# A change to a kernel

A Trainium2 kernel in raw Bass. Each change is traced through the code before it is run; then its result is given, and at the end why.

## The inputs

From the reference program:

~~~python
D_MODEL = 1024
BATCH = 1
SEQ = 512
DEPTH = 1
CHUNK = 64
Q_BLOCK = 128
EPS = 1e-6
SB_HEADS = 8
SB_HEAD_DIM = 64
SB_WIDTH = SB_HEADS * SB_HEAD_DIM
MLA_HEADS = 8
MLA_NOPE_DIM = 64
MLA_ROPE_DIM = 32
MLA_V_DIM = 64
MLA_Q_LORA = 384
MLA_KV_LORA = 256
MLA_QK_DIM = MLA_NOPE_DIM + MLA_ROPE_DIM
MLA_WIDTH = MLA_HEADS * MLA_V_DIM
ROPE_THETA = 10000.0
N_BRANCH = 2
IN_SPLIT_SIZES = (SB_WIDTH, SB_WIDTH, SB_WIDTH, SB_WIDTH,
                  MLA_Q_LORA, MLA_KV_LORA, MLA_ROPE_DIM, MLA_WIDTH,
                  N_BRANCH * D_MODEL)
IN_COLS = sum(IN_SPLIT_SIZES)
DEPTH_2 = 2
N_MIXERS = 2
N_HEADS = 16
HEAD_DIM = D_MODEL // N_HEADS
CONV_WIDTH = 3
D_FF = 4 * D_MODEL
PLE_DIM = 256
N_ATTN = (DEPTH_2 + 1) // 2
N_CONV = DEPTH_2 // 2
RMS_EPS = 1e-6
NEG_INF = -1e30
_drawn_inputs = setup_inputs
def setup_inputs(seed=0):
    out = dict(first_inputs(seed))
    for name, value in second_inputs(seed + 1).items():
        if name != "x":
            out[name + "_2"] = value
    return out
def setup_inputs(seed=0):
    import zlib
    import numpy as np
    out = dict(_drawn_inputs(seed))
    spreads = {}
    factors = {'norm_in_g': 8.0, 'b_gate': 5.283, 'q_norm_g': 8.0, 'kv_norm_g': 8.0, 'norm_f_g': 4.138}
    for name, (base, spread) in spreads.items():
        noise = np.random.default_rng([zlib.crc32(name.encode()), seed]).standard_normal(out[name].shape)
        drawn = base * np.exp(spread * noise) if base else spread * noise
        out[name] = __import__('jax').numpy.asarray(drawn.astype(out[name].dtype))
    for name, factor in factors.items():
        out[name] = (out[name] * factor).astype(out[name].dtype)
    return out
~~~

## The kernel

This version passes the check below. Parts that the changes do not touch are left out, as marked.

~~~python
from contextlib import ExitStack
import concourse.bass as bass
import numpy as np
from concourse import mybir
F32 = mybir.dt.float32
F32R = mybir.dt.float32r
BF16 = mybir.dt.bfloat16
ALU = mybir.AluOpType
ACT = mybir.ActivationFunctionType
AX = mybir.AxisListType.X
P = 128
S = 512
D = 1024
KT = D // P
# ... lines 15 to 161 left out
    def add(self, name, k=1):
        self.n[name] = self.n.get(name, 0) + k
        return self.n[name]
    def __getitem__(self, name):
        return self.n.get(name, 0)
def hybrid_block_kernel(nc, ins, out):
# ... lines 168 to 170 left out
    with ctx:
# ... lines 172 to 208 left out
        sq = sb("sq", [P, 2, S])
# ... lines 210 to 252 left out
        stash_saved = sem("stash_saved")
# ... lines 254 to 278 left out
        x_sum_hi = sem("x_sum_hi")
        x_sum_ready = sem("x_sum_ready")
# ... lines 281 to 356 left out
        PE_MLA = "z0 g0 z1 g1 z2 t0 z3 t1 z4 g2 t2 z5 t3 z6 g3 v0 t4 z7 g4 t5 t6 g5 t7 g6 g7 v1"
        ACT_MLA = "e0 e1 y1 p0 e2 p1 w0 e3 p2 p3 s2 w1 e4 e5 p4 y2 e6 p5 e7 p6 r0 p7 s3 r1"
        DVE_MLA = "m0 m1 m2 m3 p0 p1 p2 m4 p3 m5 c0 c1 c2 y1 m6 p4 c3 m7 p5 s2 p6 g0 p7 y2 x0 x1 s3 g1"
        PE_FOX = "z0 g0 z1 g1 z2 t0 t1 z3 g2 z4 t2 g3 z5 t3 g4 z6 t4 t5 z7 v0 g5 t6 t7 g6 g7 v1"
        ACT_FOX = "w0 y0 e0 e1 w1 p0 e2 s2 p1 e3 p2 p3 e4 e5 y1 e6 s3 p4 p5 e7 r0 p6 p7 r1"
        DVE_FOX = "m0 m1 c0 m2 c1 p0 m3 s2 p1 m4 m5 p2 p3 y0 m6 c2 m7 c3 y1 p4 p5 g0 p6 p7 x0 x1 s3 g1"
        PE_NEAR = "z0 z1 z2 g0 g1 t0 t1 z3 g2 z4 t2 z5 g3 t3 z6 g4 t4 t5 v0 g5 z7 g6 g7 t6 t7 a0 v1"
        ACT_NEAR = "y0 e0 e1 p0 p1 e2 w0 w1 e3 p2 p3 e4 e5 e6 o0 o1 p4 p5 y1 r0 e7 p6 p7 s2 r1"
        DVE_NEAR = "m0 m1 m2 m3 p0 y0 c0 c1 p1 p2 m4 m5 p3 m6 c2 c3 o0 o1 p4 y1 m7 p5 g0 x0 x1 p6 p7 s2"
        PE_LAST = "z0 z1 z2 g1 t0 z3 t1 g2 t2 t3 z4 z5 z6 g3 t4 z7 g4 v0 t5 g5 t6 t7 g6 v1"
        ACT_LAST = "e0 s1 p0 e1 y0 e2 o2 e3 p1 o3 w0 p2 y1 o4 p3 e4 o5 w1 e5 o6 e6 e7 p4 p5 r0 p6 p7 r1"
        DVE_LAST = "m0 m1 m2 h1 p0 m3 s1 o2 y0 p1 o3 c0 p2 m4 o4 y1 p3 o5 m5 c1 m6 m7 c2 c3 p4 p5 o6 g0 p6 p7 g1"
        ACT_MLA_LAST = "e0 e1 y1 p0 e2 p1 w0 e3 p2 p3 w1 e4 e5 p4 o0 e6 p5 o1 e7 p6 r0 p7 o2 r1"
        DVE_MLA_LAST = "m0 m1 m2 m3 p0 p1 p2 m4 p3 m5 c0 c1 c2 y1 m6 p4 c3 m7 p5 o0 p6 g0 o1 p7 x0 x1 o2 g1"
        EARLY_OUT = {"mla": 3, "fox": 7}
        PE_FIRST = {kind: "g0 z0 z1" + order[len("z0 g0 z1"):] for kind, order in (("mla", PE_MLA), ("fox", PE_FOX))}
# ... lines 373 to 408 left out
        def sum_inverse(hh):
            return sq[hh * HD:(hh + 1) * HD, 0, :]
# ... lines 411 to 426 left out
        OPERAND = ("b11", "b21", "t1", "t3", "b22", "t2", "t4")
        HID_ORDER = {"b11": 1, "b21": 2, "b22": 2, "t1": 3, "t3": 4, "t2": 5, "t4": 5}
# ... lines 429 to 460 left out
        def hidden(c, what, hl, pair):
            if what == "t1":
                return hidden_t1(hl, pair)
            if what == "t3":
                return hidden_t3(c, hl, pair)
            if what in ("t2", "t4"):
                return hidden_t24(hl, pair)[:, ("t2", "t4").index(what), :]
            return hidden_blocks({"b11": 0, "b21": 2, "b22": 3}[what], hl, pair, 1)[:, 0, :]
# ... lines 469 to 512 left out
            number = product_up_number(layer, c, u)
            return up_copied(layer, c, u) if g == 0 else (up_mixed, 4 * number + (0, 1, 3, 4)[g])
        def up_bank_read(layer, c, b, before=4):
            for u in reversed(range(before)):
                if b in UP_BANKS[c][u]:
                    return up_read(layer, c, u, UP_BANKS[c][u].index(b))
            if b < PRODUCTS:
                return product_read(layer, c - 1, 1, b)
            if c == 1:
                return tile_read, tab.tile[tab.first[f"mlp{layer}"] + 8]
            return up_bank_read(layer, c - 1, b)
        def x_sum(what, hl, kp):
            if what == "t4":
                return head_qk[:, 2 * hl + kp // 2, TOKENS[kp % 2]]
            home = e_sums[:, kp, :] if what == "t3" else x_sums[:, kp + (KT // 2 if what == "t2" else 0), :]
            return home[:, TOKENS[hl]]
        def x_sum_made(what, kp):
            if what == "t4":
                return head_qk_sums[:, 2 + kp // 2, TOKENS[kp % 2]]
            return wt({"t1": X, "t2": X + KT // 2, "t3": 0}[what] + kp)[:, TOKENS[1]]
        def x_first_sums(kp):
            both = work[:, X * S:(X + KT) * S].rearrange("p (a k n) -> p a k n", a=2, n=S)
            return both[:, :, kp, TOKENS[1]]
        UP_OPERAND = ("b11", "b21", "t2", "t1", "t3", "b22", "t4")
        UP_HOME = ((0, 0), (1, 0), (1, 1), (2, 0), (2, 1), (3, 0), (3, 1))
        def up_operand(what, hl, kp):
            if what[0] == "t":
                return x_sum(what, hl, kp)
            return act_a[:, hl, kp + (KT // 2 if what[1] == "2" else 0), TOKENS[0 if what[2] == "1" else 1]]
        def x_sum_count(layer, kp, parts, done_):
            return parts * (KT // 2 * layer + kp) + done_
        def copies_made(layer, c, o, i):
            before = (2 * PRODUCTS + 1 + UP_PER_LAYER) * layer
            return before + (PRODUCTS * o + i + 1 if c == 0 else 2 * PRODUCTS + UP_PER_LAYER + 1)
        def up_copied(layer, c, u):
            return prod_copied, (2 * PRODUCTS + 1) * layer + 2 * PRODUCTS + product_up_number(layer, c, u) + 1
        def adds_made(layer, c, o, i):
            before = (5 * PRODUCTS - 1) * layer
            return before + (4 * PRODUCTS + i if c == LAST else 2 * PRODUCTS * (c - 1) + PRODUCTS * o + i + 1)
        def product_read(layer, c, o, i):
            by_scalar = c == 0 or (c == LAST and i == 0)
            return (prod_copied, copies_made(layer, c, o, i)) if by_scalar else (prod_added, adds_made(layer, c, o, i))
        def up_unit_number(layer, c, u):
            return 4 * MLP_CHUNKS * layer + 4 * c + u
        ACT_THIRD = ("g14 g15 s0 b0 t0 g16 v0 g17 s1 b1 g18 t1 g19 v1 g20 o2 N6 N7 p0 p1 p2 p3 s2 b2 t2 v2 "
                     "p4 p5 p6 p7 s3 b3 p8 t3 p9 v3 p10 p11 p12 p13 ")
        ACT_MLP = ("s0 b0 t0 v0 U3 s1 b1 t1 v1 p0 p1 p2 p3 s2 b2 t2 v2 X0 p4 p5 H0 p6 p7 s3 b3 p8 t3 p9 v3 X1 p10 p11 H1 p12 p13 "
                   "X2 p14 p15 H2 a0 p16 a1 p17 X3 a2 p18 a3 p19 H3 a4 p20 a5 p21 a6 p22 p23 p24 p25 p26 "
                   "p27 a7 n0 a8 a9 n1 a10 n2 a11 a12 a13 n3",
                   ACT_THIRD + "p14 p15 p16 p17 p18 p19 p20 p21 p22 p23 p24 p25 p26 p27 i0 i1 i2 i3",
                   "i4 i5 i6 o0 N2 N3 " + ACT_THIRD + "p14 p15 p16 p17 p18 p19 p20 p21 p22 p23 p24 p25 p26 p27 n0 n1 n2 n3",
                   ACT_THIRD.replace("s2 b2", "s2 B0 b2") + "k0 c0 c1 c2 j0 q0 q1 q2 q3 n0 q4 q5 q6 q7")
# ... lines 565 to 572 stand in the diff
                   "e0 l0 c0 l1 l2 l3 c1 l4 l5 e1 l6 c2 l7 j0 n0 f0 f1 f2 f3")
        MIXES = ((5, 4, 5, 0), (1, 1, 3, 0), (0, 0, 4, 0), (6, 5, 6, 1), (1, 1, 5, 2), (2, 2, 6, 4), (3, 3, 6, 4))
        def output_tile(kind, i):
            return wt(TILES[kind]["k"] + 2 * i if kind == "mla" else TILES[kind]["q"] + i)
        UPPER = (6, 7, 4, 5)
        def out_parts(kind, hl, k):
            return act_a[:, hl, k, :] if kind == "fox" else act_b[:, hl, UPPER[k], :]
        FIRST_ORDER = "h0 u0 h1 u1 h2 h3 v1 q0 q1 w0 q2 h4 h5 q3 h6 h7 w1 q4 q5 q6 q7"
        FIRST_LO_ORDER = "l0 u0 l1 u1 e0 l2 e1 l3 v1 e2 e3 w0 l4 e4 l5 e5 l6 e6 l7 e7 w1"
        WARM = tmp[:, 0, 0:2 * P]
        FOX_ORDER = "f0 g0 h1 q0 h2 w1 q1 h3 q2 h4 q3 h5 q4 h6 q5 h7 q6 q7"
        HI_ORDER = "e0 h0 e1 e2 h1 e3 q0 h2 q1 w1 h3 q2 q3 h4 q4 h5 q5 h6 q6 h7 q7"
        HALVED = {"sb_qk": (1,), "fox_qk": (1,), "mlp0": (1,), "ple_gate0": (1,), "conv_in": (1,), "mlp1": (1,),
                  "ple_gate1": (1,)}
        CONV_ORDER = "e0 f0 g0 e1 e2 h1 e3 q0 h2 q1 w1 h3 q2 q3 h4 q4 h5 q5 h6 q6 h7 q7"
        CONV_NORM_ORDER = "f0 b0 g0 c0 f1 g1 m1 a1 m2 l1 a2 m3 l2 a3 w1 m4 l3 a4 m5 l4 a5 m6 l5 a6 m7 l6 a7 l7"
        NORM_ORDER = "m0 a0 m1 l0 a1 m2 l1 a2 m3 l2 a3 w1 m4 l3 a4 m5 l4 a5 m6 l5 a6 m7 l6 a7 l7"
        FINAL_ORDER = "f0 g0 f1 g1 m1 m2 l1 m3 l2 w1 m4 l3 m5 l4 m6 l5 m7 l6 l7"
        BOTH = 5
        FIRST_UNITS = [(u, k) for k in range(BOTH) for u in (0, 1)] + [(u, k) for u in (0, 1) for k in range(BOTH, KT)]
        SUM_BEFORE = (1, KT - 2)
        SCALED = 4
        OUT_X, OUT_E, EG = 8, X, 16
        TOKENS = (slice(0, S // 2), slice(S // 2, S))
        OUT_PIECES = [(a, slice(0, D)) for a in range(3)] + [(3, slice(a, b)) for a, b in ((0, 512), (512, 768), (768, D))]
        LAST_SQUARE = 0
        def ssum_part(hl):
            return act_b[:, hl, KT - 1, :]
        def token_sums_at(pl, half):
            return banks[(pl.bank + 3) % 4] if half else banks[7]
        def token_major(at):
            return work[:, at * S:(at + KT) * S].rearrange("p (a n) -> p a n", a=TT)
        def valid(kt):
            return slice(kt * P, S)
        STICK_PARTS = TT + 1 + TT
        STICK_SUM = (TT - 1, slice(0, 2 * P))
        SOFTPLUS_PART = (1, 2, 4, 5)
        def weights_part(r):
            return TT + 2 + r
        def stick_hi(act, A, h, r, offset):
            kt = TT - 1 - r
            act.wait_ge(A["w_exp" if offset else "masked"], 4 * h + r + 1)
            if r == 0 and offset == 0:
                act.wait_ge(A["out"], FREE + h)
            if r == 0 and offset:
                act.wait_ge(A["summed"], FREE + 4 * h + TT)
            nc.scalar.activation(act_b[:, 0, kt, valid(kt)], tmp[:, kt, valid(kt)], ACT.Copy).then_inc(A["part_hi"], 1)
        def stick_sum_hi(act, A, h):
            kt, cols = STICK_SUM
            act.wait_ge(A["rows_added"], h + 1)
            nc.scalar.activation(act_b[:, 0, kt, cols], tmp[:, kt, cols], ACT.Copy).then_inc(A["part_hi"], 1)
        @block.sync
        def _(sp):
# ... lines 626 to 678 left out
            sp.dma_start(x_stash, work[:, X * S:(X + KT) * S]).then_inc(stash_saved, 16)
# ... lines 680 to 845 left out
        def _(pe):
# ... lines 847 to 972 left out
            def statistics_of_parts():
# ... lines 974 to 977 left out
                n.add("sq", KT)
# ... lines 979 to 985 left out
            def end_statistics():
                pe.wait_ge(sq_done, n["squares"])
                nc.tensor.matmul(banks[7][:, :], ones, sq[:, (n["squares"] - 1) % 2, :], start=False, stop=True)\
# ... lines 989 to 994 left out
            def sum_over_features(tiles, summed):
                pe.wait_ge(sq_added, n.add("sq", summed))
# ... lines 997 to 1297 left out
            def mlp_up_products(layer, name, c, u):
                pl = Place(tab, name, 8 * c + u)
                number = product_unit_number(layer, c, u)
                for i in range(PRODUCTS):
# ... lines 1302 to 1305 left out
                    if UP_OPERAND[i][0] == "t":
                        pe.wait_ge(x_sum_ready, x_sum_count(layer, KT // 2 - 1, 7, 7))
# ... lines 1308 to 1311 left out
                    for kp in range(KT // 2):
                        three(mlp_bank(name, UP_BANKS[c][u][g])[:, TOKENS[half]], [w[hl][:, kp * P:kp * P + P] for hl in (0, 1)],
# ... lines 1314 to 1360 left out
            def embed_gate(layer):
# ... lines 1362 to 1396 left out
                for half in range(2):
                    pe.wait_ge(gained, KT + half)
                    turn_out(EG + KT - 1, half)
                    if half == 0:
                        pe.wait_ge(sq_added, n.add("sq", KT - 2))
# ... lines 1402 to 1408 left out
            def tokens_half(pl, half, k_tiles):
                dst = bank(pl, 1 + half)
                for k in k_tiles:
# ... lines 1412 to 1414 left out
                    three(dst[:, TOKENS[half]], [weights(pl, hl, c, c + P) for hl in (0, 1)],
                          [act_a[:, hl, k, TOKENS[half]] for hl in (0, 1)], k == 0, k == KT - 1,
# ... lines 1417 to 1424 left out
            def token_sums(half, parts, pl):
                at = token_sums_at(pl, half)
                for part in parts:
                    squares = (ssum[:, :], sq[:, 1 - LAST_SQUARE, :], sq[:, LAST_SQUARE, :])[part]
# ... lines 1429 to 1443 left out
        def _(act):
# ... lines 1445 to 1483 left out
            def square(src, k, parity):
                if not isinstance(k, int) or k >= 2:
                    act.wait_ge(sq_added, n["added"] + k - 1)
                nc.scalar.activation(sq[:, parity, :], src, ACT.Square).then_inc(sq_done, 1)
# ... lines 1488 to 1490 left out
            def norm_input(gain, order, following=None, meanwhile=None):
                base, x0 = n["in"], n["x"]
                for what, k in steps(order):
# ... lines 1494 to 1497 left out
                    elif what in "fg":
# ... lines 1499 to 1503 left out
                        nc.scalar.activation(act_a[:, 0, 0, TOKENS[half]], wt(X)[:, TOKENS[half]], ACT.Copy, scale=col(gain))\
# ... lines 1505 to 1609 left out
            def stick_pair(i, first=False, last=False):
                for hh in range(2):
# ... lines 1612 to 1657 left out
                    nc.scalar.activation(sq[0:HD, hh, :], banks[4 + hh][HD:2 * HD, :], ACT.Copy).then_inc(parts_copied, 1)
# ... lines 1659 to 1821 left out
            def mlp(layer):
                name = f"mlp{layer}"
                def hidden_square(c, u):
                    pl = Place(tab, name, 8 * c + u)
                    act.wait_ge(hid_ready, HID_PARTS * up_unit_number(layer, c, u))
                    if u in PRODUCT_UPS[c]:
# ... lines 1828 to 1830 left out
                        nc.scalar.activation(quarters[:, 0:4:3, :], in_halves(sq[:, 0, :]), ACT.Relu).then_inc(hid_square, 1)
                        act.wait_ge(up_mixed, 4 * number + 4)
                        nc.scalar.activation(quarters[:, 1:3, :], in_halves(sq[:, 1, :]), ACT.Relu).then_inc(hid_square, 1)
# ... lines 1834 to 1843 left out
                def up_copy(c, u):
# ... lines 1845 to 1847 left out
                    nc.scalar.activation(ssum[:, TOKENS[0]], mlp_bank(name, UP_BANKS[c][u][0])[:, TOKENS[0]], ACT.Copy)\
                        .then_inc(prod_copied, 1)
                def x_gain(kp):
                    if kp:
                        act.wait_ge(x_sum_ready, x_sum_count(layer, kp - 1, 7, 4))
                    for h in range(2):
                        k = kp + h * KT // 2
                        nc.scalar.activation(sq[:, h, :], wt(X + k), ACT.Copy, scale=col(G_NORM2 + 48 * layer + 16 + k))\
                            .then_inc(x_sum_hi, 1)
                def x_sums_hi(kp):
                    act.wait_ge(x_sum_ready, x_sum_count(layer, kp, 7, 4))
                    both = x_sums[:, kp:KT:KT // 2, :]
                    nc.scalar.activation(both[:, :, TOKENS[0]], x_first_sums(kp), ACT.Copy).then_inc(x_sum_hi, 1)
                    for what in ("t3", "t4"):
                        nc.scalar.activation(x_sum(what, 0, kp), x_sum_made(what, kp), ACT.Copy).then_inc(x_sum_hi, 1)
                def hidden_hi(c, u):
                    number = up_unit_number(layer, c, u)
                    act.wait_ge(hid_square, hidden_squared(layer, c, u, 0))
                    if c < LAST:
                        dst, src_ = hidden_blocks(0, 0, u, 1)[:, 0, :], tmp[:, 0, TOKENS[0]]
# ... lines 1868 to 1872 left out
                def hidden_t13_hi(c, u):
                    act.wait_ge(hid_sums, 3 * up_unit_number(layer, c, u) + 1)
                    nc.scalar.activation(hidden_t1(0, u), tmp[:, 2, TOKENS[0]], ACT.Copy).then_inc(hid_hi, 1)
                    if c == LAST:
                        act.wait_ge(mixed, len(MIXES) * (2 * layer + 1))
                    nc.scalar.activation(hidden_t3(c, 0, u), tmp[:, 2, TOKENS[1]], ACT.Copy).then_inc(hid_hi, 1)
# ... lines 1879 to 1908 left out
                def output_square(k):
# ... lines 1910 to 1915 left out
                    nc.scalar.activation(in_halves(sq[:, (n["squares"] + k) % 2, :]), mlp_out(k), ACT.Square)\
# ... lines 1917 to 1919 left out
                def keep_outside():
                    act.wait_ge(x_ready, n["x"])
                    nc.scalar.dma_start(x_stash, x_tiles).then_inc(stash_saved, 16)
                    act.wait_ge(tile_read, tab.extra[name] + 4)
                    nc.scalar.dma_start(e_stash, e_tiles).then_inc(stash_saved, 16)
                    nc.scalar.dma_start(p_stash, p_parts).then_inc(stash_saved, 16)
                def bring_back():
                    act.wait_ge(prod_done, product_done(layer, LAST, PRODUCT_UPS[LAST][-1], PRODUCTS - 1))
                    act.wait_ge(stash_saved, 16 + 48 * (layer + 1))
# ... lines 1929 to 1990 left out
            def embed_gate(layer):
                name = f"ple_gate{layer}"
                for j in range(4):
# ... lines 1994 to 2010 left out
                    def sigmoid_half(half):
                        act.wait_ge(tile_read, pl.tile + 2 + half)
                        nc.scalar.activation(tmp[:, 3, TOKENS[half]], tmp[:, 1, TOKENS[half]], ACT.Sigmoid).then_inc(gate_out, 1)
                    assert (n["squares"] + KT - 1) % 2 == LAST_SQUARE or layer == 0
                    def square_half(half):
                        act.wait_ge(gated, n.add("gated"))
                        act.wait_ge(sq_added, n["added"] + KT - 2)
                        nc.scalar.activation(sq[:, LAST_SQUARE, TOKENS[half]], wt(KT - 1)[:, TOKENS[half]], ACT.Square).then_inc(sq_done, 1)
# ... lines 2019 to 2093 left out
        def _(dve):
# ... lines 2095 to 2099 left out
            def split(pl):
# ... lines 2101 to 2103 left out
                V.tensor_tensor(wsp[:, pl.wslot, 1, :], raw[:, pl.slot, :], wsp[:, pl.wslot, 0, :].bitcast(F32),
                                ALU.subtract).then_inc(w_split, 1)
            def split_share(pl, share, begun):
# ... lines 2107 to 2111 left out
                lo = V.tensor_tensor(wsp[:, pl.wslot, 1, cols], raw[:, pl.slot, cols], wsp[:, pl.wslot, 0, cols].bitcast(F32),
                                     ALU.subtract)
                if share == 3:
                    lo.then_inc(w_split, 1)
            def split_half(name, j, half):
# ... lines 2117 to 2119 left out
                V.tensor_tensor(wsp[:, pl.wslot, 1, cols], raw[:, pl.slot, cols], wsp[:, pl.wslot, 0, cols].bitcast(F32),
                                ALU.subtract).then_inc(w_split if half else half_split, 1)
            def ahead(name, j, i=0, per=0, passes=1):
                split(Place(tab, name, j, i, per, passes, ahead=1))
            def third_after_norm(name):
# ... lines 2125 to 2132 left out
                for half in range(2):
                    dve.wait_ge(*((w_hi, pl.u + 1) if half else (third_hi, n.add("third"))))
                    cols = slice(half * UNIT // 2, (half + 1) * UNIT // 2)
                    lo = V.tensor_tensor(wsp[:, pl.wslot, 1, cols], raw[:, pl.slot, cols], wsp[:, pl.wslot, 0, cols].bitcast(F32),
                                         ALU.subtract)
# ... lines 2138 to 2145 left out
            def low(dst, src, hi, sem_, scale=None):
                if scale is None:
                    V.tensor_tensor(dst, src, hi.bitcast(F32), ALU.subtract).then_inc(sem_, 1)
                else:
                    V.scalar_tensor_tensor(out=dst, in0=src, scalar=scale, in1=hi.bitcast(F32), op0=ALU.mult,
                                           op1=ALU.subtract).then_inc(sem_, 1)
# ... lines 2152 to 2154 left out
            def head_lo(half, gain):
# ... lines 2156 to 2159 left out
                cols = TOKENS[half]
                low(act_a[:, 1, 0, cols], wt(X)[:, cols], act_a[:, 0, 0, cols], in_ready if half else head_lo_ready, col(gain))
            def add_normed(tiles_at, gain, next_gain, following):
# ... lines 2163 to 2171 left out
                def add(k):
                    dve.wait_ge(out_scaled, n["scaled"] + k + 1)
                    if k == 0 and tiles_at is None:
                        dve.wait_ge(stash_back, 16 + 48 * n.add("mlp"))
                    V.tensor_tensor(wt(X + k), banks[SCALED + k % 2][:, :], wt(X + k), ALU.add).then_inc(x_ready, 1)
                def scale_half(half):
                    cols = TOKENS[half]
# ... lines 2179 to 2181 left out
                def add_half(half):
# ... lines 2183 to 2186 left out
                    cols = TOKENS[half]
# ... lines 2188 to 2324 left out
            def gather(kind, i, hh):
# ... lines 2326 to 2336 left out
                else:
                    h = 2 * i + hh
                    both = sq[0:HD, hh, :]
# ... lines 2340 to 2347 left out
            dve.wait_ge(stash_saved, 16)
            dve.wait_ge(silu_done, 4)
            def stick_pair(i, first=False, last=False):
                for hh in range(2):
# ... lines 2352 to 2386 left out
                    if last and hh:
                        pl = Place(tab, "c_rope", 0)
                        dve.wait_ge(w_hi, pl.u + 1)
                        V.tensor_tensor(rope_cols(pl, 1), rope_raw(pl), rope_cols(pl, 0).bitcast(F32), ALU.subtract)
# ... lines 2391 to 2559 left out
            for what, k in steps(FINAL_ORDER):
# ... lines 2561 to 2568 left out
                elif what in "fg":
                    half = "fg".index(what)
                    V.scalar_tensor_tensor(out=wt(X)[:, TOKENS[half]], in0=wt(X)[:, TOKENS[half]], scalar=col(G_F),
                                           in1=banks[7][:, TOKENS[half]], op0=ALU.mult, op1=ALU.mult)\
# ... lines 2573 to 2600 left out
            V.tensor_tensor(decay_parts[32:32 + FOX_HEADS, :].bitcast(F32R), total, hi, ALU.subtract).then_inc(forget_log, 1)
# ... lines 2602 to 2643 left out
            def mlp(layer):
                name = f"mlp{layer}"
                def hidden_t13(c, u):
                    dve.wait_ge(hid_square, hidden_squared(layer, c, u, 1))
                    V.tensor_tensor(in_halves(tmp[:, 2, :]), tmp[:, 0:2, TOKENS[1]], in_halves(tmp[:, 0, :]),
                                    ALU.subtract).then_inc(hid_sums, 1)
                def hidden_t24_sums(number):
                    dve.wait_ge(hid_sums, 3 * number + 1)
                    V.tensor_tensor(tmp[:, 3, TOKENS[0]], tmp[:, 2, TOKENS[1]], tmp[:, 0, TOKENS[0]], ALU.add)\
                        .then_inc(hid_sums, 1)
                    dve.wait_ge(hid_sums, 3 * number + 2)
                    V.tensor_tensor(tmp[:, 3, TOKENS[1]], tmp[:, 1, TOKENS[0]], tmp[:, 3, TOKENS[0]], ALU.subtract)\
                        .then_inc(hid_sums, 1)
                def hidden_lo(c, u):
                    number = up_unit_number(layer, c, u)
                    dve.wait_ge(hid_hi, HID_PARTS * number + 1)
                    if c < LAST:
                        hi, lo = (hidden_blocks(0, hl, u, 1)[:, 0, :] for hl in (0, 1))
                        low(lo, tmp[:, 0, TOKENS[0]], hi, hid_ready)
# ... lines 2663 to 2666 left out
                def hidden_t13_lo(c, u):
                    number = up_unit_number(layer, c, u)
                    dve.wait_ge(hid_hi, HID_PARTS * number + 3)
                    low(hidden_t1(1, u), tmp[:, 2, TOKENS[0]], hidden_t1(0, u), hid_ready)
                    dve.wait_ge(hid_hi, HID_PARTS * number + 4)
                    low(hidden_t3(c, 1, u), tmp[:, 2, TOKENS[1]], hidden_t3(c, 0, u), hid_ready)
                def hidden_t24_lo(c, u):
                    dve.wait_ge(hid_hi, HID_PARTS * up_unit_number(layer, c, u) + 5)
                    low(hidden_t24(1, u), in_halves(tmp[:, 3, :]), hidden_t24(0, u), hid_ready)
                def weight_sums(c, j):
                    pl = Place(tab, name, 8 * c + j)
                    number = product_unit_number(layer, c, j)
                    s1, s3, s2 = (by_blocks(sums[:, k, :]) for k in range(3))
                    if number:
                        dve.wait_ge(prod_split, (PRODUCTS - 1) * number)
                    dve.wait_ge(raw_landed[pl.slot], pl.landed)
                    V.tensor_tensor(s1, weight_part(pl, j, 1, 0), weight_part(pl, j, 1, 1), ALU.add).then_inc(sum_made, 1)
                    V.tensor_tensor(s3, weight_part(pl, j, 0, 0), weight_part(pl, j, 1, 0), ALU.subtract).then_inc(sum_made, 1)
                    dve.wait_ge(sum_made, 4 * number + 1)
                    V.tensor_tensor(s2, s1, weight_part(pl, j, 0, 0), ALU.subtract).then_inc(sum_made, 1)
                def fourth_sum(c, j):
                    pl = Place(tab, name, 8 * c + j)
                    number = product_unit_number(layer, c, j)
                    dve.wait_ge(sum_made, 4 * number + 3)
                    dve.wait_ge(prod_split, (PRODUCTS - 1) * number + (4 if j < 4 else 3))
                    V.tensor_tensor(by_blocks(sums[:, 0, :]), weight_part(pl, j, 0, 1), by_blocks(sums[:, 2, :]), ALU.subtract)\
                        .then_inc(sum_made, 1)
                def product_lo(c, j, i):
                    pl = Place(tab, name, 8 * c + j)
                    if i < PRODUCTS - 1:
                        dve.wait_ge(prod_hi, (PRODUCTS - 1) * product_unit_number(layer, c, j) + i + 1)
                    else:
                        dve.wait_ge(w_hi, pl.u + 1)
                    hi, lo = (by_blocks(product_weights(pl, i, hl)) for hl in (0, 1))
                    low(lo, product_source(pl, j, i), hi, prod_split if i < PRODUCTS - 1 else w_split)
                def up_mix(c, u, step):
                    number = product_up_number(layer, c, u)
                    second, third, fourth = (mlp_bank(name, b) for b in UP_BANKS[c][u][1:])
                    if step == 0:
                        if number:
                            dve.wait_ge(hid_square, relu_done(layer, number - 1))
                        dve.wait_ge(*up_copied(layer, c, u))
                        dve.wait_ge(prod_done, product_done(layer, c, u, 2))
                        first = ssum[:, TOKENS[0]][:, None, :].to_broadcast((P, 2, S // 2))
                        V.tensor_tensor(in_halves(sq[:, 0, :]), in_halves(second[:, :]), first, ALU.add).then_inc(up_mixed, 1)
                        return
                    dve.wait_ge(up_mixed, 4 * number + step)
                    if step == 1:
                        dve.wait_ge(prod_done, product_done(layer, c, u, 4))
                        both = sq[:, 0, TOKENS[1]][:, None, :].to_broadcast((P, 2, S // 2))
                        V.tensor_tensor(in_halves(sq[:, 1, :]), in_halves(third[:, :]), both, ALU.add).then_inc(up_mixed, 1)
                    elif step == 2:
                        V.tensor_tensor(sq[:, 0, TOKENS[1]], third[:, TOKENS[0]], sq[:, 1, TOKENS[1]], ALU.add).then_inc(up_mixed, 1)
# ... lines 2720 to 2737 stand in the diff
                    low(both[:, :, TOKENS[1]], x_first_sums(kp), both[:, :, TOKENS[0]], x_sum_ready)
                    for at, what in enumerate(("t3", "t4")):
                        dve.wait_ge(x_sum_hi, x_sum_count(layer, kp, 5, 4 + at))
                        low(x_sum(what, 1, kp), x_sum_made(what, kp), x_sum(what, 0, kp), x_sum_ready)
                def unit_half_lo(pl, half):
                    if half:
                        dve.wait_ge(w_hi, pl.u + 1)
                    else:
                        dve.wait_ge(part_hi, n.add("part"))
                    cols = slice(half * UNIT // 2, (half + 1) * UNIT // 2)
                    lo = V.tensor_tensor(wsp[:, pl.wslot, 1, cols], raw[:, pl.slot, cols],
                                         wsp[:, pl.wslot, 0, cols].bitcast(F32), ALU.subtract)
                    if half:
                        lo.then_inc(w_split, 1)
                def product_out(c, at):
                    o, i = divmod(at, PRODUCTS)
                    dve.wait_ge(prod_done, products_done(layer, c, PRODUCTS * (2 * o + 1) + i))
                    acc = accumulator(o, ACC[i])
                    if c == 1:
                        dve.wait_ge(prod_copied, copies_made(layer, 0, o, i))
                    V.tensor_tensor(acc, mlp_bank(name, i)[:, :], acc, ALU.add).then_inc(prod_added, 1)
                def mix(o, k):
                    dst, a, b, after = MIXES[k]
                    if k == 0:
                        dve.wait_ge(prod_added, adds_made(layer, LAST - 1, o, PRODUCTS - 1))
                    if after:
                        dve.wait_ge(mixed, len(MIXES) * (2 * layer + 1 - o) + after)
                    V.tensor_tensor(accumulator(o, dst), accumulator(o, a), accumulator(o, b), ALU.add).then_inc(mixed, 1)
                def last_product(step):
                    i = (1, 2, 2, 3, 4, 5, 5, 6)[step]
                    dve.wait_ge(prod_done, products_done(layer, LAST, PRODUCTS + i))
                    src_ = mlp_bank(name, i)[:, :]
                    acc = [accumulator(0, slot) for slot in range(7)]
                    own = 3 * layer
                    if step == 0:
                        dve.wait_ge(kept_added, 2 * layer + 1)
                        V.tensor_tensor(acc[0], src_, acc[0], ALU.add).then_inc(prod_added, 1)
                    elif step == 1:
                        V.tensor_tensor(acc[3], src_, acc[3], ALU.add).then_inc(own_added, 1)
                    elif step == 2:
                        V.tensor_tensor(acc[1], src_, acc[1], ALU.add).then_inc(prod_added, 1)
                    elif step == 3:
                        dve.wait_ge(prod_copied, copies_made(layer, LAST, 0, 0))
                        V.tensor_tensor(acc[5], src_, acc[4], ALU.add).then_inc(prod_added, 1)
                    elif step == 4:
                        dve.wait_ge(prod_added, adds_made(layer, LAST, 0, 2))
                        V.tensor_tensor(acc[1], src_, acc[1], ALU.add).then_inc(prod_added, 1)
                    elif step == 5:
                        dve.wait_ge(prod_added, adds_made(layer, LAST, 0, 3))
                        V.tensor_tensor(acc[6], src_, acc[5], ALU.add).then_inc(own_added, 1)
                    elif step == 6:
                        dve.wait_ge(prod_added, adds_made(layer, LAST, 0, 4))
                        V.tensor_tensor(acc[1], src_, acc[1], ALU.add).then_inc(prod_added, 1)
                    else:
                        dve.wait_ge(kept_added, 2 * layer + 2)
                        V.tensor_tensor(acc[2], src_, acc[2], ALU.add).then_inc(prod_added, 1)
                def add_kept(k):
                    if k:
                        dve.wait_ge(own_added, 2 * layer + 2)
                    else:
                        dve.wait_ge(prod_copied, copies_made(layer, LAST, 0, 0))
                    slot, kept = ((0, 4), (2, 6))[k]
                    both = accumulators(0, slot)
                    addend = accumulator(0, kept)[:, None, :].to_broadcast((P, 2, S))
                    V.tensor_tensor(both, both, addend, ALU.add).then_inc(kept_added, 1)
                def last_out(m):
                    dve.wait_ge(tile_done, tab.tile[tab.first[name] + 8 * LAST + 7] + m + 1)
                    if m == 0:
                        dve.wait_ge(mixed, len(MIXES) * (2 * layer + 1))
                    out_ = mlp_out(4 + m)
                    V.tensor_tensor(out_, in_halves(last_banks(name)[m][:, :]), out_, ALU.add).then_inc(tile_read, 1)
                third_after_norm(name)
                n.add("stat")
                for c in range(MLP_CHUNKS):
                    for what, k in steps(DVE_MLP[c]):
                        if what == "U":
                            ahead(name, 8 * c + k - 1)
                        elif what == "T":
                            hidden_t13(c, k)
                        elif what == "y":
                            hidden_t24_sums(up_unit_number(layer, c, k))
                        elif what == "b":
                            hidden_lo(c, k)
                        elif what == "t":
                            hidden_t13_lo(c, k)
                        elif what == "v":
                            hidden_t24_lo(c, k)
                        elif what == "S":
                            weight_sums(c, 4 + k)
                        elif what in "GI":
                            weight_sums(c + (what == "I"), k)
                        elif what == "z":
                            fourth_sum(c, 4 + k)
                        elif what in "FK":
                            fourth_sum(c + (what == "K"), k)
                        elif what == "p":
                            product_lo(c, 4 + k // PRODUCTS, k % PRODUCTS)
                        elif what == "g":
                            product_lo(c, k // PRODUCTS, k % PRODUCTS)
                        elif what == "i":
# ... lines 2838 to 2845 stand in the diff
                            unit_half_lo(Place(tab, name, 8 * c + k // 2), k % 2)
                        elif what == "A":
                            product_out(c - 1, k)
                        elif what == "n" and c < LAST:
                            unit_half_lo(Place(tab, name, 8 * c + 8 + k // 2), k % 2)
                        elif what == "n":
                            split(Place(tab, f"ple_gate{layer}", 0))
                        elif what == "c" and k < 2:
                            unit_half_lo(Place(tab, name, 8 * LAST + 6), k)
                        elif what == "c":
                            split(Place(tab, name, 8 * LAST + 7))
                        elif what == "a":
                            product_out(c, k)
                        elif what in ("x", "m"):
                            mix(("x", "m").index(what), k)
                        elif what == "e":
                            add_kept(k)
                        elif what == "l":
                            last_product(k)
                        elif what == "f":
                            last_out(k)
                        else:
                            split_projection(f"ple_gate{layer}")
                split_half(f"ple_gate{layer}", 1, 0)
                add_normed(None, G_NORM2 + 48 * layer + 24, G_NORM2 + 48 * layer + 32, f"ple_gate{layer}")
            def embed_gate(layer):
                name = f"ple_gate{layer}"
                for j in range(4):
                    pl = Place(tab, name, j)
                    if j == 0:
                        third_after_norm(name)
                        wait_rstd()
                    elif j > 1:
                        ahead(name, j)
                    late = j == 3
                    scaled(tmp[:, 0, :], pl, 0)
                    if not late:
                        scaled(tmp[:, 1, :], pl, 1)
                    for m in range(2):
                        if late and m and layer == 1:
                            last_halves(pl)
                            return
                        if late and m:
                            scaled(tmp[:, 1, :], pl, 1)
                        dve.wait_ge(gate_out, n.add("gate"))
                        k = 2 * j + m
                        V.tensor_tensor(wt(k), wt(k), tmp[:, 2 + m, :], ALU.mult).then_inc(gated, 1)
                        if layer == 1:
                            dve.wait_ge(gated, KT + k + 1)
                            V.tensor_scalar(wt(EG + k), wt(k), col(G_NORM2 + 48 + 40 + k), None, ALU.mult).then_inc(gained, 1)
                dve.wait_ge(gated, KT * (layer + 1))
                split_half("conv_in", 1, 0)
                add_normed(0, G_NORM2 + 40, G_NORM2 + 48, "conv_in")
            def last_halves(pl):
                k = KT - 1
                def scaled_half(half):
                    cols = TOKENS[half]
                    V.tensor_tensor(tmp[:, 1, cols], done(pl, 1 + half)[:, cols], rstd[:, cols], ALU.mult).then_inc(tile_read, 1)
                def gated_half(half):
                    cols = TOKENS[half]
# ... lines 2906 to 2908 left out
                    if half:
                        V.tensor_tensor(sq[:, LAST_SQUARE, cols], wt(k)[:, cols], wt(k)[:, cols], ALU.mult).then_inc(sq_done, 1)
# ... lines 2911 to 2981 left out
        def _(pool):
            n = Steps()
            def sum_squares(tiles, last=0):
# ... lines 2985 to 2987 left out
                done = n.add("squares", tiles) - tiles
                added = n.add("added", tiles - last) - (tiles - last)
                def add(k, parity):
                    pool.wait_ge(sq_done, done + k + 1)
                    nc.gpsimd.tensor_tensor(ssum[:, :], ssum[:, :], sq[:, parity, :], ALU.add).then_inc(sq_added, 1)
                    pool.wait_ge(sq_added, added + k + 1)
                pool.wait_ge(sq_done, done + 2)
                nc.gpsimd.tensor_tensor(ssum[:, :], sq[:, 0, :], sq[:, 1, :], ALU.add).then_inc(sq_added, 2)
                pool.wait_ge(sq_added, added + 2)
                pairs = (tiles - last) // 2
                if pairs > 1:
                    with pool.Fori(1, pairs) as i:
                        for m in range(2):
                            add(2 * i + m, (done + m) % 2)
                if (tiles - last) % 2:
                    add(tiles - last - 1, (done + tiles - last - 1) % 2)
            sum_squares(KT)
            A = ATT["sb"]
            with pool.Fori(0, SB_HEADS // 2) as i:
                for hh in range(2):
                    h = 2 * i + hh
                    for r in range(TT):
                        kt = TT - 1 - r
                        diagonal = tmp[:, kt, kt * P:(kt + 1) * P]
                        pool.wait_ge(A["normed"], 4 * h + r + 1)
                        nc.gpsimd.tensor_tensor(diagonal, diagonal, strict, ALU.mult).then_inc(A["masked"], 1)
                        if r == 1:
                            pool.wait_ge(pad_zero, 2)
                            pool.wait_ge(A["masked"], 4 * h + 2)
                            at, cols = STICK_SUM
                            nc.gpsimd.tensor_tensor(tmp[:, at, cols], tmp[:, 2, 2 * P:S], tmp[:, 3, 2 * P:S], ALU.add)\
                                .then_inc(A["rows_added"], 1)
            sum_squares(Q_LORA // P)
            sum_squares(KV_LORA // P)
            for h in range(MLA_HEADS):
                pl = Place(tab, "q_up", h // 4)
                q, part = wt(TILES["mla"]["q"] + h)[64:96, :], tmp[64:96, h % 2, :]
                pool.wait_ge(q_scaled, h + 1)
                pool.wait_ge(tile_read, pl.tile + h % 4 + 1)
                nc.gpsimd.tensor_tensor(q, q, part, ALU.add).then_inc(q_rotated, 1)
            sum_squares(KT, last=True)
            sum_squares(KT)
            for copied in halves_copied:
                pool.wait_ge(copied, 32 * FOX_HEADS // 2)
            def sum_mlp_squares():
                pool.wait_ge(stat_done, n["stat"])
                n.add("stat")
                done = n.add("squares", KT) - KT
                added_ = n.add("added", KT - 1) - (KT - 1)
                for k in range(KT - 1):
                    pool.wait_ge(sq_done, done + k + 1)
                    if k:
# ... lines 3040 to 3048 stand in the diff
                    sum_squares(KT, last=True)
                    sum_squares(KT)
            sum_squares(KT, last=2)
_INS = ["x", "norm_in_g", "w_in", "b_gate", "q_norm_g", "w_q_up", "kv_norm_g", "w_kv_up", "w_o_sb", "w_o_mla", "w_out",
        "norm_f_g", "p_2", "norm_g_2", "w_attn_in_2", "b_forget_2", "w_attn_out_2", "w_conv_in_2", "conv_w_2",
        "w_conv_out_2", "w_mlp_up_2", "w_mlp_down_2", "w_ple_proj_2", "w_ple_gate_2"]
def kernel(**inputs):
    import numpy as _np
    import concourse.bacc as _bacc
    from concourse import mybir as _mybir
    from concourse.bass_utils import run_bass_kernel_spmd as _run
    nc = _bacc.Bacc("TRN2", target_bir_lowering=False, num_devices=1, dynamic_dma_scratch_size=1024)
    arrays, args = {}, {}
    for name in _INS:
        arrays[f"in_{name}"] = _np.ascontiguousarray(inputs[name])
    arrays["in_consts"] = constants()
    for name, a in arrays.items():
        args[name[3:]] = nc.dram_tensor(name, a.shape, _mybir.dt.from_np(a.dtype), kind="ExternalInput").ap()
    out = nc.dram_tensor("out_0", (1, S, D), F32, kind="ExternalOutput").ap()
    hybrid_block_kernel(nc, args, out)
    r = _run(nc, [arrays], core_ids=[0])
    return r.results[0]["out_0"]
~~~

## The check

Each version is built for the chip and then run in the instruction-level simulator with its race detector on. The run must end, and the outputs must be finite and agree with the reference within bounds. A version can fail by a data race, a semaphore race, a deadlock, NaN or inf, wrong values, a read of memory that it has not written, or a refusal by the build. The simulator fills memory that was never written with NaN and refuses most reads of bytes that still belong to an earlier tile. The race detector takes semaphore waits and drains, with what follows from them, as order. Queue order serves between TensorE's matmuls and transposes, except in the row-tile case below; on another engine it does not order a compute instruction's write after an earlier compute instruction's read, whatever the distance. It also counts as data races, when nothing orders them, two engines on one PSUM bank and 32-partition quadrant, reads included; two matmuls from different row tiles of one tiling mode into one bank and quadrant; and two Pool instructions in which different Q7 cores both read or both write the same 16 partitions, the cores being counted from each operand's start partition. A wait on an engine's compute instruction covers its earlier compute instructions. Most reads of SBUF or PSUM bytes last written under another tensor's name are refused, padding included.

## Change 1, to the kernel above

~~~diff
--- before.py
+++ after.py
@@ -565,8 +565,8 @@
         DVE_THIRD = ("g14 g15 T0 b0 y0 t0 g16 v0 g17 F2 T1 b1 g18 y1 t1 g19 v1 g20 N6 N7 d8 d9 d10 S0 p0 d11 p1 p2 z0 p3 "
                      "T2 b2 y2 t2 v2 p4 p5 p6 S1 p7 T3 b3 y3 p8 t3 p9 v3 z1 p10 p11 p12 p13 ")
         DVE_DOWN = "S2 p14 p15 a0 p16 a1 z2 p17 a2 p18 a3 p19 a4 p20 a5 S3 p21 a6 p22 p23 z3 p24 p25 p26 p27 "
-        DVE_MLP = ("T0 b0 y0 t0 v0 U3 T1 b1 y1 t1 v1 S0 p0 p1 p2 z0 p3 T2 b2 y2 t2 v2 Q0 p4 p5 H0 p6 S1 p7 T3 b3 y3 p8 t3 p9 v3 z1 "
-                   "Q1 p10 p11 H1 p12 p13 S2 Q2 p14 p15 H2 p16 z2 p17 Q3 p18 p19 H3 p20 S3 p21 p22 p23 z3 p24 p25 p26 p27 n0 n1 n2 n3",
+        DVE_MLP = ("T0 b0 y0 t0 v0 U3 T1 b1 y1 t1 v1 S0 p0 p1 p2 z0 p3 T2 b2 y2 t2 v2 p4 p5 H0 p6 S1 p7 T3 b3 y3 p8 t3 p9 v3 z1 "
+                   "p10 p11 H1 p12 p13 S2 p14 p15 H2 p16 z2 p17 p18 p19 H3 p20 S3 p21 p22 p23 z3 p24 p25 p26 p27 n0 n1 n2 n3",
                    "G2 " + DVE_THIRD + DVE_DOWN + "I0 a7 i0 a8 i1 i2 a9 i3 K0",
                    "A10 i4 i5 i6 A11 A12 d0 N2 d1 d2 N3 A13 G2 d3 " + DVE_THIRD + DVE_DOWN + "n0 a7 a8 n1 a9 a10 n2 a11 a12 n3 a13",
                    "m0 m1 m2 m3 m4 m5 m6 x0 x1 x2 x3 x4 x5 x6 G2 " + DVE_THIRD +
@@ -2720,18 +2720,6 @@
                     else:
                         dve.wait_ge(prod_done, product_done(layer, c, u, 6))
                         V.tensor_tensor(sq[:, 1, :], fourth[:, :], sq[:, 1, :], ALU.add).then_inc(up_mixed, 1)
-                def x_sums_made(kp):
-                    dve.wait_ge(x_sum_hi, x_sum_count(layer, kp, 5, 2))
-                    if kp == 0:
-                        dve.wait_ge(stash_saved, 16 + 48 * (layer + 1))
-                    (b11, b12), (b21, b22) = ([sq[:, h, TOKENS[t]] for t in range(2)] for h in range(2))
-                    t1, t2, t3, t4 = (x_sum_made(f"t{i}", kp) for i in range(1, 5))
-                    V.tensor_tensor(t1, b12, b11, ALU.subtract).then_inc(x_sum_ready, 1)
-                    V.tensor_tensor(t3, b22, b12, ALU.subtract).then_inc(x_sum_ready, 1)
-                    dve.wait_ge(x_sum_ready, x_sum_count(layer, kp, 7, 1))
-                    V.tensor_tensor(t2, b22, t1, ALU.subtract).then_inc(x_sum_ready, 1)
-                    dve.wait_ge(x_sum_ready, x_sum_count(layer, kp, 7, 3))
-                    V.tensor_tensor(t4, b21, t2, ALU.subtract).then_inc(x_sum_ready, 1)
                 def x_sums_lo(kp):
                     both = x_sums[:, kp:KT:KT // 2, :]
                     dve.wait_ge(x_sum_hi, x_sum_count(layer, kp, 5, 3))
@@ -2838,8 +2826,6 @@
                             product_lo(c + (k < 4), 0, k)
                         elif what == "d":
                             up_mix(c, k // 4, k % 4)
-                        elif what == "Q":
-                            x_sums_made(k)
                         elif what == "H":
                             x_sums_lo(k)
                         elif what == "N":
@@ -3040,9 +3026,26 @@
                         pool.wait_ge(sq_added, added_ + k)
                     nc.gpsimd.tensor_tensor(ssum[:, :], ssum[:, :] if k else rstd[:, :], sq[:, (done + k) % 2, :], ALU.add)\
                         .then_inc(sq_added, 1)
+            def x_sums_made(layer, kp):
+                pool.wait_ge(x_sum_hi, x_sum_count(layer, kp, 5, 2))
+                if kp == 0:
+                    pool.wait_ge(stash_saved, 16 + 48 * (layer + 1))
+                else:
+                    pool.wait_ge(x_sum_ready, x_sum_count(layer, kp - 1, 7, 7))
+                (b11, b12), (b21, b22) = ([sq[:, h, TOKENS[t]] for t in range(2)] for h in range(2))
+                t1, t2, t3, t4 = (x_sum_made(f"t{i}", kp) for i in range(1, 5))
+                add = nc.gpsimd.tensor_tensor
+                add(t1, b12, b11, ALU.subtract).then_inc(x_sum_ready, 1)
+                add(t3, b22, b12, ALU.subtract).then_inc(x_sum_ready, 1)
+                pool.wait_ge(x_sum_ready, x_sum_count(layer, kp, 7, 1))
+                add(t2, b22, t1, ALU.subtract).then_inc(x_sum_ready, 1)
+                pool.wait_ge(x_sum_ready, x_sum_count(layer, kp, 7, 3))
+                add(t4, b21, t2, ALU.subtract).then_inc(x_sum_ready, 1)
             for layer in range(2):
                 sum_squares(KT, last=True)
                 sum_squares(KT)
+                for kp in range(KT // 2):
+                    x_sums_made(layer, kp)
                 sum_mlp_squares()
                 sum_squares(KT)
                 if layer == 0:
~~~

### Trace

**Step 1. The hunks.**
- `DVE_MLP[0]`: `Q0`..`Q3` leave the vector order; `H0`..`H3` stay.
- The vector `x_sums_made(kp)` goes. It read `sq`, wrote `wt(X+kp)`, `wt(X+4+kp)`, `wt(kp)` (second token halves) and `head_qk_sums`, waited on `x_sum_hi`, `stash_saved`, `x_sum_ready`, and added 4 to `x_sum_ready` per trip.
- The `"Q"` branch of the dispatcher goes.
- Pool gains `x_sums_made(layer, kp)` with the same operands and one new wait for kp > 0. It is called four times per layer between the second `sum_squares(KT)` and `sum_mlp_squares()`.

**Step 2. Names and legality.** `x_sum_count`, `x_sum_made`, `sq`, `stash_saved`, `x_sum_hi` and `x_sum_ready` belong to the enclosing kernel function. No `Q` remains in the printed `DVE_MLP[0]`. Later orders are printed in part, and what can be seen there holds no `Q`. The operands are `sq` halves of [128, 256], wide tiles and `head_qk_sums`, all in SBUF, so the rule that GpSimd cannot touch PSUM is kept. The call form `tensor_tensor(out, a, b, ALU.x)` is the one Pool already uses. The source names and destination names are unchanged, so no byte is read under a new name.

**Step 3. Counts by hand, layer 0.** `x_sum_count(0, kp, 7, d)` is 7·kp + d.
- kp = 0: Pool waits `x_sum_hi` ≥ 2 (both `x_gain(0)` copies) and `stash_saved` ≥ 64. t1 and t3 bring `x_sum_ready` to 2; the wait ≥ 1 precedes t2, which brings 3; the wait ≥ 3 precedes t4, which brings 4.
- ACT `x_sums_hi(0)` waits ≥ 4 and takes `x_sum_hi` to 3, 4, 5. Vector `x_sums_lo(0)` waits 3, 4, 5 in turn and takes `x_sum_ready` to 5, 6, 7.
- kp = 1: Pool waits `x_sum_hi` ≥ 7 and `x_sum_ready` ≥ 7, then counts 8 to 11; the vector engine adds 12 to 14.
- kp = 3: Pool starts after 21, reaches 25; the vector engine reaches 28, which is the PE's wait `x_sum_count(layer, 3, 7, 7)`.
- Layer 1, kp = 0: `x_sum_hi` ≥ 22, then 29 to 32.

**Step 4. Two engines now increment `x_sum_ready`: can one meet a wait meant for the other?** The vector increments 5 to 7 need `x_sum_hi` ≥ 3, which ACT gives only after `x_sum_ready` ≥ 4, so all four Pool increments of the trip precede them. In the other direction, Pool's next increments stand behind `pool.wait_ge(x_sum_ready, x_sum_count(layer, kp - 1, 7, 7))`. Without that line Pool could start on `x_sum_hi` ≥ 7 while the vector increments were still pending. At layer 1, kp = 0 that line is skipped. There PE has waited for 28 before its products, the MLP of layer 0 has finished with ACT consuming those products, and `x_gain(0)` of layer 1 follows on ACT; `x_sum_hi` ≥ 22 therefore carries the order. The increments stay partitioned.

**Step 5. Read after write inside Pool.** t2 reads t1, and t4 reads t2. The Trainium skill's GPSIMD engine page says consecutive Pool instructions are not a barrier between Q7 cores and asks for a semaphore wait. The waits for 7·kp + 1 and 7·kp + 3 stand exactly there. Moreover every operand starts at partition 0 and spans 128, so each core meets only its own partitions; t1 and t3 both reading b12 assign it to the same cores. Earlier Pool work on `[64:96, :]` of the q tiles used other cores, but `q_rotated` feeds the MLA attention, which precedes the whole MLP chain ending in `x_sum_hi`.

**Step 6. `sq`, reads against overwriting.** `x_gain(kp)` for kp > 0 waits on `x_sum_count(layer, kp - 1, 7, 4)`, so Pool's four reads are complete before ACT rewrites both halves. After kp = 3 the next printed writer is `up_mix` step 0. For number 0 it has no `hid_square` wait, which raises the question whether the vector engine's former program order was doing the work. It waits `product_done(layer, c, u, 2)`; `UP_OPERAND[2]` is `"t2"`, whose product waits on `x_sum_ready` 28. In addition `H3` on the vector engine waits `x_sum_hi`, which ACT raised after 25. Both cover t4. ACT's own rectifying reads of `sq` come behind `up_mixed`.

**Step 7. `x_gain(0)` has no Pool wait.** Its writes must follow Pool's earlier statistics reads of `sq`. Those reads and that chain through `sq_added`, the statistics matmul and the normalised input are not moved by the diff.

**Step 8. Destinations on Pool: earlier readers.** `wt(X+k)` was read whole by `x_gain`, closed by `x_sum_hi` ≥ 5·kp + 2. It was also read by the vector `low` in the norm; ACT's `s0`..`v2` before `X0` wait on PE products and on `hid_sums`, a vector semaphore whose wait covers earlier vector instructions. The stash DMAs read X, the e tiles and p parts; the Pool wait for 64 is 16 from sync plus three times 16 from ACT. `e_stash` itself was issued after `tile_read` reached `tab.extra[name] + 4`, so the consumers of that projection precede it too. For kp > 0 Pool's own sequence keeps the stash wait ahead.

**Step 9. Waits removed from the vector engine.** The lost ones are `x_sum_hi` 5·kp + 2, `stash_saved` 64 and the two `x_sum_ready` waits. `x_sums_lo` waits `x_sum_hi` 5·kp + 3, given by ACT after Pool's 7·kp + 4, which stands behind Pool's `stash_saved`; hence each removed wait is inherited. The `low` for t4 may write over the made sum's place in `head_qk`, yet it reads and writes in one instruction after ACT has copied (`x_sum_hi` 5·kp + 5). The vector engine touches the accumulators only in later chunks.

**Step 10. Return of the stash.** `bring_back` waits on the last up product of chunk `LAST`. PE passed `x_sum_ready` 28 before its t products, so the DMA writes over X, e and p follow Pool's writes. Layer 1's Pool writes stand behind its own `stash_saved` ≥ 112.

**Step 11. Deadlock?** ACT runs `X0 p4 p5 H0 ... X1 p10 p11 H1`. Pool trip 0 needs `X0` and the stash only. ACT `H0` needs trip 0; vector `H0` needs ACT `H0`; Pool trip 1 needs vector `H0` and `X1`; ACT `H1` needs trip 1. Each arrow points forward in every queue. Pool's place after the input statistics is early enough, and `sum_mlp_squares` concerns squares ACT makes after `H3`. The vector engine merely has fewer stops before `p4`. The ACT dispatch of `keep_outside` is not printed, but the former vector `Q0` required it at the same point.

**Step 12. Values.** Operand order in the four subtractions is identical, in fp32. The shared port with the vector engine costs time only.

**Step 13. Weighing.** No fault was found. The riskiest new access is Pool's read of `sq` and its share of `x_sum_ready`; the `kp - 1, 7, 7` wait closes the semaphore question, and `x_gain`'s wait with PE's wait for 28 closes the overwriting. Residual risk lies in unprinted aliasing. The forecast is that the version passes.

Verdict before the run: it passes the check (chance of passing: 85 in 100).

### Result

The version passed the check.

## Why change 1 passed

A near version failed with a semaphore race:

~~~text
SemaphoreRace: Pool (I-18986) waits for semaphore $151 x_sum_ready >= 15, which can be met by DVE (I-16517) (incremented it to 12), DVE (I-16519) (incremented it to 13), DVE (I-16521) (incremented it to 14), Pool (I-18983) (incremented it to 15) and also by DVE (I-16517) (incremented it to 12), DVE (I-16519) (incremented it to 13), Pool (I-18983) (incremented it to 15), Pool (I-18984) (incremented it to 16): on hardware the wait may pass after either.
~~~

From that version to this one:

~~~diff
--- before.py
+++ after.py
@@ -3031,4 +3031,6 @@
                 if kp == 0:
                     pool.wait_ge(stash_saved, 16 + 48 * (layer + 1))
+                else:
+                    pool.wait_ge(x_sum_ready, x_sum_count(layer, kp - 1, 7, 7))
                 (b11, b12), (b21, b22) = ([sq[:, h, TOKENS[t]] for t in range(2)] for h in range(2))
                 t1, t2, t3, t4 = (x_sum_made(f"t{i}", kp) for i in range(1, 5))
~~~

Moving the four subtractions to Pool makes two engines increment `x_sum_ready`, where one had done so. The line that keeps this right is `pool.wait_ge(x_sum_ready, x_sum_count(layer, kp - 1, 7, 7))`, the only difference from the near version.

Without it, trip kp = 2 of layer 0 needs only `x_sum_hi` ≥ 12 on Pool. `x_gain(2)` gives that after `x_sum_ready` ≥ 11, so the vector increments to 12, 13 and 14 of trip 1 may still be pending. Pool's wait `x_sum_count(layer, kp, 7, 1)` is 15. The message gives two ways to 15: three DVE increments and one from Pool, or two DVE increments (without I-16521) and two from Pool. It states the rule: on hardware the wait may pass after either.

The added line makes Pool wait for 14 first, so 15 can come only from its own t1. Vector increments cannot run early either: `x_sums_lo` needs `x_sum_hi` ≥ 5·kp + 3, which ACT gives after `x_sum_ready` ≥ 7·kp + 4.

In the former kernel all these increments came from the vector queue in program order. `sq` stays safe because `x_gain` waits for the previous trip's fourth sum.

The trace in hindsight. The forecast was right. One sentence of step 4 is false for the trip it names, and step 2 says that the later vector orders are printed in part, though the diff's context and the line after it print them whole. Step 4 decided it: it names the `kp - 1, 7, 7` wait and says that without it Pool could start "while the vector increments were still pending". The near version's message confirms that for trip 2. At `x_sum_hi` ≥ 7, trip 1 of layer 0, it is false: before `X1`, ACT runs `t3`, which waits for `hid_sums` ≥ 10 from the vector engine's `T3`, and `T3` stands behind `H0` in `DVE_MLP[0]`, so the increments to 5, 6 and 7 are already covered. Between `H1` and `X2` ACT has no such step, only `p12 p13`. The counts of step 3 recompute: 7 and 11 for trip 1, 21, 25 and 28 for trip 3, 22 and 29 to 32 for layer 1. The result settles for the simulator the deadlock, stash and aliasing doubts. Step 7 rested on statistics code left out in part, step 11 on the unprinted place of `keep_outside`, and step 5 partly on attention code that follows `q_rotated`.

To carry over. When work moves to another engine and keeps incrementing a semaphore that the old engine also increments, check at every loop trip that each increment a wait does not count is ordered after that wait or after the increments it counts, so that no wait can be met by a different mix of increments.
